# A change to a kernel

A Trainium2 kernel in Tile. Each change is traced through the code before it is run; then its result is given, and at the end why.

## The inputs

From the reference program:

~~~python
D_MODEL = 1024
BATCH = 1
SEQ = 512
DEPTH = 2
GRID_W = 64
HEAD_DIM = 64
Q_BLOCK = 128
ROPE_THETA = 10000.0
EPS = 1e-6
A_HEADS = 8
A_KV_HEADS = 2
B_HEADS = 8
B_Q_RANK = 384
B_KV_RANK = 256
B_NOPE = 64
B_ROPE = 32
B_V = 64
C_HEADS = 16
C_WIN_ROWS = 8
C_WIN_COLS = 16
D_FF = 4 * D_MODEL
A_Q = A_HEADS * HEAD_DIM
A_KV = A_KV_HEADS * HEAD_DIM
EVEN_SPLITS = (A_Q, A_Q + A_KV, A_Q + 2 * A_KV, A_Q + 2 * A_KV + B_Q_RANK,
               A_Q + 2 * A_KV + B_Q_RANK + B_KV_RANK)
EVEN_IN = A_Q + 2 * A_KV + B_Q_RANK + B_KV_RANK + B_ROPE
MIX_WIDTH = A_HEADS * HEAD_DIM + B_HEADS * B_V
C_WIDTH = C_HEADS * HEAD_DIM
N_EVEN = (DEPTH + 1) // 2
N_ODD = DEPTH // 2
kernel_name = "hybrid_gqa_mla_natten_encoder"
_drawn_inputs = setup_inputs
def setup_inputs(seed: int = 0) -> dict:
    key = jax.random.key(seed)
    ks = jax.random.split(key, 20)
    def w(k, shape, fan_in):
        return jax.random.normal(k, shape, jnp.float32) * (fan_in ** -0.5)
    def gain(k, shape):
        return 1.0 + 0.05 * jax.random.normal(k, shape, jnp.float32)
    return {
        "x": jax.random.normal(ks[0], (BATCH, SEQ, D_MODEL), jnp.float32),
        "norm_mix": gain(ks[1], (DEPTH, D_MODEL)),
        "ev_w_in": w(ks[2], (N_EVEN, D_MODEL, EVEN_IN), D_MODEL),
        "ev_a_q_norm": gain(ks[3], (N_EVEN, HEAD_DIM)),
        "ev_a_k_norm": gain(ks[4], (N_EVEN, HEAD_DIM)),
        "ev_b_q_norm": gain(ks[5], (N_EVEN, B_Q_RANK)),
        "ev_b_w_uq": w(ks[6], (N_EVEN, B_Q_RANK, B_HEADS * (B_NOPE + B_ROPE)), B_Q_RANK),
        "ev_b_kv_norm": gain(ks[7], (N_EVEN, B_KV_RANK)),
        "ev_b_w_ukv": w(ks[8], (N_EVEN, B_KV_RANK, B_HEADS * (B_NOPE + B_V)), B_KV_RANK),
        "ev_w_out": w(ks[9], (N_EVEN, MIX_WIDTH, D_MODEL), MIX_WIDTH),
        "od_w_qkv": w(ks[10], (N_ODD, D_MODEL, 3 * C_WIDTH), D_MODEL),
        "od_rpb": 0.1 * jax.random.normal(ks[11], (N_ODD, C_HEADS, 2 * C_WIN_ROWS - 1, 2 * C_WIN_COLS - 1), jnp.float32),
        "od_w_out": w(ks[12], (N_ODD, C_WIDTH, D_MODEL), C_WIDTH),
        "norm_ffn": gain(ks[13], (DEPTH, D_MODEL)),
        "ffn_w_up": w(ks[14], (DEPTH, D_MODEL, D_FF), D_MODEL),
        "ffn_w_down": w(ks[15], (DEPTH, D_FF, D_MODEL), D_FF),
        "final_norm": gain(ks[16], (D_MODEL,)),
    }
def setup_inputs(seed=0):
    import zlib
    import numpy as np
    out = dict(_drawn_inputs(seed))
    spreads = {}
    factors = {'norm_mix': 3.628,
     'ev_a_q_norm': 8.0,
     'ev_a_k_norm': 8.0,
     'ev_b_q_norm': 8.0,
     'ev_b_kv_norm': 8.0,
     'od_rpb': 7.032}
    for name, (base, spread) in spreads.items():
        noise = np.random.default_rng([zlib.crc32(name.encode()), seed]).standard_normal(out[name].shape)
        drawn = base * np.exp(spread * noise) if base else spread * noise
        out[name] = __import__('jax').numpy.asarray(drawn.astype(out[name].dtype))
    for name, factor in factors.items():
        out[name] = (out[name] * factor).astype(out[name].dtype)
    return out
~~~

## The kernel

This version passes the check below. Parts that the changes do not touch are left out, as marked.

~~~python
import math
from contextlib import ExitStack
import concourse.bass as bass
import concourse.tile as tile
from concourse import mybir
from concourse._compat import with_exitstack
F32 = mybir.dt.float32
F32R = mybir.dt.float32r
I32 = mybir.dt.int32
AF = mybir.ActivationFunctionType
ALU = mybir.AluOpType
AX = mybir.AxisListType
PSUM = bass.MemoryType.PSUM
S = 512
D = 1024
P = 128
KD = D // P
# ... lines 18 to 25 left out
def f32(ap):
    return ap.bitcast(F32)
@with_exitstack
def encoder_kernel(ctx: ExitStack, tc: tile.TileContext, ins, out, dbg=None):
    nc = tc.nc
    PE, ACT, DVE, POOL, SP = nc.tensor, nc.scalar, nc.vector, nc.gpsimd, nc.sync
    big = ctx.enter_context(tc.tile_pool(name="big", bufs=1))
    wp = ctx.enter_context(tc.tile_pool(name="wp", bufs=3))
# ... lines 34 to 38 left out
    free = list(range(NSLOT))
# ... lines 40 to 49 left out
    class Slot:
        def __init__(self, dt=F32R):
            self.i = take()[0]
            self.t = big.tile([P, 1024], dt, tag=f"a{self.i}", name=nm("a"))
        def pair(self):
            return self.t.rearrange("p (a b) -> p a b", a=2)
        def free(self):
            give(self.i)
# ... lines 58 to 63 left out
    def stb():
        return bank("t", 2)
    def ob():
        return bank("o", 1)
    def scratch(dt=F32):
        return scp.tile([P, 512], dt, tag="sc", name=nm("sc"))
    def tiny(n, dt=F32):
        return tp.tile([P, n], dt, tag=f"ti{n}", name=nm("ti"))
    def keep(shape, dt, name):
        return big.tile(shape, dt, tag=name, name=name)
# ... lines 74 to 86 left out
    w_in = ins["ev_w_in"][0]
# ... lines 88 to 118 left out
        DVE.tensor_scalar(yi, v.bitcast(I32), 1, None, op0=ALU.logical_shift_right)
# ... lines 120 to 130 left out
    def chunk(parts, nk, ncol, heads=None, eng=None, first=False):
        raw = wp.tile([P, 1024], F32, tag="raw", bufs=4, name=nm("raw"))
        r3 = raw[:, 0 : nk * ncol].rearrange("p (k n) -> p k n", k=nk)
        for lo, n, src in parts:
            dst = r3[:, :, lo : lo + n]
            if len(src.shape) == 3:
                SP.dma_start(dst, src)
            else:
                for k in range(nk):
                    SP.dma_start(dst[:, k].rearrange("p (z m) -> p z m", z=src.shape[2]), src[:, k])
        hi = wp.tile([P, 1024], F32R, tag="whi", name=nm("whi"))
# ... lines 142 to 153 stand in the diff
            r4 = r3.rearrange("p k (h e) -> p k h e", h=hn)
            for e0, n, o in ((0, na, 0), (na, nb, hn * na)):
# ... lines 156 to 175 stand in the diff
        SP.dma_start(raw[:, 0:512].rearrange("p (k n) -> p k n", k=2), rows(w, k0, 2)[:, :, c0 : c0 + 256])
        r = raw.rearrange("p (b n) -> p b n", n=P)
        POOL.tensor_tensor(r[:, 6], r[:, 0], r[:, 1], op=ALU.subtract)
        POOL.tensor_tensor(r[:, 4:6], r[:, 2:3].to_broadcast([P, 2, P]), r[:, 0:7:6], op=ALU.add)
        POOL.tensor_tensor(r[:, 7], r[:, 3], r[:, 5], op=ALU.subtract)
# ... lines 181 to 188 stand in the diff
            self.raw = {}
            self.np = nk // 2
        def number(self, kp, b):
            return 3 * kp + b if b < 3 else 3 * self.np + 4 * kp + b - 3
        def at(self, kp, b):
            q = self.number(kp, b)
            return self.slots[q // 2].t.rearrange("p (q z n) -> p q z n", q=2, z=2)[:, q % 2]
        def sums(self, kp, fill_x):
            raw, t = Slot(F32), Slot(F32)
            self.raw[kp] = raw, t
            for z in range(2):
                fill_x(2 * kp + z, raw.t[:, S * z : S * z + S])
            r, t_ = (s_.t.rearrange("p (b n) -> p b n", n=256) for s_ in (raw, t))
            POOL.tensor_tensor(t_[:, 0:2], r[:, 0:1].to_broadcast([P, 2, 256]), r[:, 1:3], op=ALU.subtract)
            POOL.tensor_tensor(t_[:, 2], r[:, 2], t_[:, 0], op=ALU.subtract)
            POOL.tensor_tensor(t_[:, 3], r[:, 3], t_[:, 2], op=ALU.subtract)
        def split(self, kp):
            for b in range(7):
                i = self.number(kp, b) // 2
                if i not in self.slots:
                    self.slots[i] = Slot()
            raw, t = self.raw.pop(kp)
            r, t_ = (s_.t.rearrange("p (b n) -> p b n", n=256) for s_ in (raw, t))
            b = 0
            while b < 7:
                q = self.number(kp, b)
                n = 2 if b in (3, 5) or (b < 2 and q % 2 == 0) else 1
                s_ = r[:, 1 + b : 1 + b + n] if b < 3 else t_[:, b - 3 : b - 3 + n]
                if n == 1:
                    d = self.at(kp, b)
                    hi, lo, s_ = d[:, 0], d[:, 1], s_[:, 0]
                else:
                    q = self.number(kp, b)
                    d = self.slots[q // 2].t.rearrange("p (q z n) -> p q z n", q=2, z=2)
                    hi, lo = d[:, :, 0], d[:, :, 1]
                ACT.activation(hi, s_, AF.Copy)
                DVE.tensor_tensor(lo, s_, f32(hi), op=ALU.subtract)
                b += n
            raw.free()
            t.free()
        def free(self):
            for s_ in self.slots.values():
                s_.free()
# ... lines 232 to 264 left out
    def product(w, k0, xk, cols, evac, banks=None, kstep=2, stride=None, eng=None):
# ... lines 266 to 275 left out
        for kk in range(0, nk, kstep):
# ... lines 277 to 280 left out
            else:
                src = rows(w, k0 + kk, n)
                parts = [(o, m, src[:, :, c : c + m]) for o, c, m in runs]
            ids.append(plan(parts, n, ncols, None, eng))
        def run():
            bk = (banks or group)(len(cols))
            def one(kk, k, j):
                hi, lo = weights(ids[kk // kstep])
                x, o, m = xk[kk + k], offs[j], cols[j][1]
                mm3(bk[j][0:m, :], hi[:, k, o : o + m], lo[:, k, o : o + m], x[:, 0, :], x[:, 1, :],
                    kk + k == 0, kk + k == nk - 1)
            for kk in range(0, nk, kstep):
                n = min(kstep, nk - kk)
                last = kk + kstep >= nk
                for a in range(len(cols) if last else n):
                    for b in range(n if last else len(cols)):
                        one(kk, *((b, a) if last else (a, b)))
                        yield MM3
                    if last:
                        evac(a, bk[a][0 : cols[a][1], :])
# ... lines 301 to 308 left out
    class Fill:
        def __init__(self):
            self.q, self.credit = [], 0.0
        def add(self, name, gen):
            self.q.append((name, gen))
        def step(self):
            try:
# ... lines 316 to 321 stand in the diff
                self.step()
            if not self.q:
                self.credit = 0.0
        def until(self, name):
            while any(n == name for n, _ in self.q):
                self.step()
            self.credit = min(self.credit, 0.0)
    fill = Fill()
    def mm3(o, wh, wl, xh, xl, first, last):
        PE.matmul(o, wh, xh, start=first, stop=False)
        PE.matmul(o, wh, xl, start=False, stop=False)
# ... lines 333 to 339 stand in the diff
        if k:
            (eng or POOL).tensor_tensor(acc, acc, sq, op=ALU.add)
    def compact_r(acc):
        b = stb()
        for i in range(4):
            PE.matmul(b[:, i : i + 1], acc[:, i * P : (i + 1) * P], ones[:, 0:1], start=True, stop=True)
# ... lines 346 to 348 left out
    def bcast_cols(col_ap, nparts, bk):
        for i in range(4):
            PE.transpose(bk[0:nparts, i * P : (i + 1) * P], col_ap(i), ident)
    X = [Slot() for _ in range(KD)]
    acc = pp.tile([P, S], F32, tag="p", name=nm("acc"))
    def make_x(k):
        b = stb()
        for j in range(4):
            o = 256 * j + P * (k % 2)
            PE.transpose(b[:, j * P : (j + 1) * P], xq[k // 2].t[:, o : o + P], ident)
# ... lines 359 to 361 left out
        ACT.activation(x3[:, 0], bt, AF.Copy, scale=g)
        DVE.scalar_tensor_tensor(x3[:, 1], bt, g, f32(x3[:, 0]), op0=ALU.mult, op1=ALU.subtract)
        DVE.tensor_copy(hT[:, k, :].rearrange("p (c r) -> p c r", r=ROWS), bt)
# ... lines 365 to 388 stand in the diff
        v = keep([P, 4 * n], F32, name)
        v3 = v.rearrange("p (i n) -> p i n", i=4)
        DVE.tensor_tensor(v3, tb[:, 0 : 4 * n].rearrange("p (i n) -> p i n", i=4),
                          r0sq.unsqueeze(2).to_broadcast([P, 4, n]), op=ALU.mult)
        DVE.tensor_scalar(v, v, 1.0, EPS, op0=ALU.mult, op1=ALU.add)
        y = rsqrt(v, 4 * n)
        DVE.tensor_tensor(v3, y.rearrange("p (i n) -> p i n", i=4),
                          r0.unsqueeze(2).to_broadcast([P, 4, n]), op=ALU.mult)
        return v3
# ... lines 398 to 404 left out
    def ind2(t):
        return cst[:, C_I2 + 2 * t : C_I2 + 2 * t + 2]
    QS = [Slot(F32) for _ in range(2)]
# ... lines 408 to 410 left out
    def rope_q(t):
        QA.append(Slot())
        src = QS[t // 2].t[:, S * (t % 2) : S * (t % 2) + S]
        if t:
            hold["rope"] = rope(src, cosA, sinA, sw16, far=True)
            return
        rt = rope(src, cosA, sinA, sw16)
        q = QA[t].pair()
        for e in range(2):
# ... lines 420 to 435 stand in the diff
    r0 = keep([P, 4], F32, "r0")
    r0sq = keep([P, 4], F32, "r0sq")
    KA = [Slot() for _ in range(2)]
    VA = Slot()
    rpA, rpB = Slot(F32), Slot(F32)
    (cosA, sinA), (cosB, sinB) = ((s_.t[:, 0:S], s_.t[:, S:]) for s_ in (rpA, rpB))
    VAv = VA.t.rearrange("p (i v e) -> p i v e", i=4, v=2)
    cqS, ckS = [], []
    hold = {}
    def ev_ka(b):
        st = stb()
        stat(b, 0, 1, ind1(4)[:, 8:10], st, 2)
        kg = scratch()
        ACT.activation(kg, b, AF.Copy, scale=gT[:, 46:47])
        rs = stats_to_tok(st, 2, "rsA")
        krot = rope(kg, cosA, sinA, sw16)
        bk = stb()
# ... lines 453 to 456 left out
        kn = scratch()
        DVE.tensor_tensor(kn, krot, bk, op=ALU.mult)
# ... lines 459 to 464 left out
    def ev_va(b):
# ... lines 466 to 470 left out
        for i in range(4):
            src = tb[:, i * P : (i + 1) * P].rearrange("p (v e) -> p v e", v=2)
# ... lines 473 to 483 left out
    sqs = [None, None]
    def stat2(z, t, last, b):
# ... lines 486 to 490 left out
        else:
            ACT.activation(sq[:, 512:1024], b, AF.Square)
            POOL.tensor_tensor(sq[:, 0:512], sq[:, 0:512], sq[:, 512:1024], op=ALU.add)
    def q_scales():
        rs = stats_to_tok(hold["stq"], 8, "rsQ")
        sc = keep([P, 4, 8], F32, "scA")
        DVE.tensor_scalar(sc, rs, -0.125, 1.0, op0=ALU.mult, op1=ALU.mult)
        hold["scA"] = sc
    mt0 = [512, 640, 0, 128, 256, 384]
# ... lines 500 to 506 stand in the diff
    load_x(0, 0)
    load_w(0)
# ... lines 509 to 537 left out
    for m in range(6):
# ... lines 539 to 544 left out
        elif m == 1:
            ev_va(banks[1])
            hold["stq"] = stb()
        else:
            ev_q(m - 2, banks[m])
    q_scales()
    rope_q(0)
    kst = Slot()
# ... lines 553 to 566 stand in the diff
        raw = scratch()[:, 0 : 32 * KD].rearrange("p (k n) -> p k n", k=KD)
        SP.dma_start(raw, rows(w_in, 0, KD)[:, :, 1408:1440])
        ACT.activation(w4[:, :, 0, :], raw, AF.Copy)
        DVE.tensor_tensor(w4[:, :, 1, :], raw, f32(w4[:, :, 0, :]), op=ALU.subtract)
        b = mmb()
        for k in range(KD):
            for z in range(2):
                PE.matmul(b[0:64, :], w4[:, k].rearrange("p z n -> p (z n)"), XP[k][:, z, :],
# ... lines 575 to 602 stand in the diff
        iq = [plan([(0, 384, rows(w_uq, 0, 2)[:, :, 384 * g : 384 * g + 384])], 2, 384, (64, 32), POOL),
              plan([(0, 384, rows(w_uq, 2, 1)[:, :, 384 * g : 384 * g + 384])], 1, 384, (64, 32), POOL)]
        iv = plan([(0, 512, rows(w_ukv, 0, 2)[:, :, 512 * g : 512 * g + 512])], 2, 512, (64, 64), POOL)
        def q_part():
            CQ = [s_.pair() for s_ in cqS]
# ... lines 608 to 630 stand in the diff
                    s_.free()
        def k_part():
            CK = [s_.pair() for s_ in ckS]
            banks = three(2)
            for m in range(2):
                for k in range(2):
                    hi, lo = (z[:, k, m * P : (m + 1) * P] for z in weights(iv))
                    mm3(banks[m], hi, lo, CK[k][:, 0, :], CK[k][:, 1, :], k == 0, k == 1)
                    yield MM3
                kn = scratch()
# ... lines 641 to 650 stand in the diff
                rpB.free()
        def v_part():
            CK = [s_.pair() for s_ in ckS]
            sB = hold["sB"]
            hi, lo = weights(iv)
            for ip in range(2):
# ... lines 657 to 659 left out
                for ii in range(2):
# ... lines 661 to 663 left out
                    for k in range(2):
                        wh, wl = hi[:, k, 256:512], lo[:, k, 256:512]
                        PE.matmul(o, CK[k][:, 0, ts], wh, start=k == 0 and ii == 0, stop=False, skip_group_check=True)
                        PE.matmul(o, CK[k][:, 0, ts], wl, start=False, stop=False, skip_group_check=True)
                        PE.matmul(o, CK[k][:, 1, ts], wh, start=False, stop=k == 1, skip_group_check=True)
                    yield 0.71
                for ii in range(2):
# ... lines 671 to 682 stand in the diff
    def out_proj(w, k0, ok, cols, name):
        def ev(j, b):
            m = cols[j]
            DVE.tensor_tensor(hT[:, m, :], hT[:, m, :], b, op=ALU.add)
        gen = product(w, k0, ok, [(P * m, P) for m in cols], ev, three if name else None)
        if name:
            fill.add(name, gen)
        else:
# ... lines 691 to 696 stand in the diff
            if i % 2 == 0:
                h["pt"] = Slot(), Slot()
            h3, l3 = (s_.t.rearrange("p (k q) -> p k q", k=4)[:, :, (i % 2) * P : (i % 2 + 1) * P] for s_ in h["pt"])
            tb = stb()
            for k in range(4):
                PE.transpose(tb[:, k * P : (k + 1) * P], p[:, k * P : (k + 1) * P], ident)
# ... lines 703 to 707 left out
        def values(h, half, pt):
# ... lines 709 to 711 left out
            for k in range(4):
                for n, m in enumerate(pt):
                    PE.matmul(o[:, 256 * half : 256 * half + 256], h["vlhs"](k), m.t[:, 256 * k : 256 * k + 256],
                              start=k == 0 and n == 0, stop=k == 3 and n == 1, skip_group_check=True)
# ... lines 716 to 730 stand in the diff
            pl = h["passes"](i)
            for n, (lh, rh) in enumerate(pl):
                PE.matmul(s, lh, rh, start=n == 0, stop=n == len(pl) - 1)
            h["done"](i)
            t = tiny(4)
# ... lines 736 to 760 stand in the diff
            if e == 0 and t < 3:
# ... lines 762 to 769 stand in the diff
                        KA[t // 2].free()
            yield dict(e=e, done=done, scale=lambda i, h=h: hold["scA"][:, i, h : h + 1],
                       passes=lambda i, q=q, k=k, e=e: [(q[:, e, i * P : (i + 1) * P], k[:, z, :]) for z in range(2)],
# ... lines 773 to 778 stand in the diff
            q, k = Q[j].pair(), K[j].pair()
            def passes(i, q=q, k=k):
# ... lines 781 to 783 left out
            def done(i, j=j):
                if i == 3:
                    Q[j].free()
                    K[j].free()
            def after(j=j):
                if j == 3:
                    for s_ in V:
# ... lines 791 to 797 stand in the diff
        yield from heads_B(1)
    count = [0]
    def step(h, i):
# ... lines 801 to 806 stand in the diff
            projB(1, True)
            out_proj(w_out, 0, ok, [3, 4, 5], "out")
            out_proj(w_out, 0, ok, [6, 7], "out")
        fill.run(1.5)
# ... lines 811 to 820 stand in the diff
        out_proj(w_out, 4, ok, [4 * c + j for j in range(4)], None)
    for s_ in O:
        s_.free()
    O.clear()
    SIZES = (6, 10, 8, 8)
    def first_product(l):
# ... lines 827 to 844 left out
        def norm():
            r = compact_r(acc)
            bk = stb()
            bcast_cols(lambda i: r[:, i : i + 1].to_broadcast([P, P]), P, bk)
            ACT.activation(rb, bk, AF.Copy)
# ... lines 850 to 898 left out
        stage, ahead, later = first_product(l)
# ... lines 900 to 922 left out
    for qr in range(8):
# ... lines 924 to 945 left out
    def rows_r1():
        r1 = keep([P, 4], F32, "r1")
        DVE.tensor_copy(r1, compact_r(acc))
        bk = stb()
# ... lines 950 to 954 left out
    def projC(t):
        def ev(j, b):
            d = PC[t]
            n_ = scratch()
            if j == 0:
                for to, fr, m in ((64, 0, 448), (0, 448, 64)):
                    DVE.scalar_tensor_tensor(n_[:, to : to + m], b[:, fr : fr + m], 0.125,
                                             hold["rb"][:, fr : fr + m], op0=ALU.mult, op1=ALU.mult)
                d["Q"] = Slot()
# ... lines 964 to 981 stand in the diff
    def valuesC(g, banks):
        ids = [plan([(0, 256, rows(w_qkv, kk, 4)[:, :, 2 * D + 256 * g : 2 * D + 256 * g + 256])], 4, 256)
               for kk in (0, 4)]
        def run():
            bk = banks()
            VC[g] = []
            def one(c, k, i):
                hi, lo = (w[:, k, :] for w in weights(ids[c]))
                o = bk[i // 2][:, 256 * (i % 2) : 256 * (i % 2) + 256]
                x = XP[4 * c + k][:, :, i * P : (i + 1) * P]
                first = c == 0 and k == 0 and i % 2 == 0
                PE.matmul(o, x[:, 0], hi, start=first, stop=False, skip_group_check=True)
                PE.matmul(o, x[:, 0], lo, start=False, stop=False, skip_group_check=True)
                PE.matmul(o, x[:, 1], hi, start=False, stop=c == 1 and k == 3, skip_group_check=True)
            for k in range(4):
                for i in range(4):
                    one(0, k, i)
                    yield 0.355
            for i in range(4):
                for k in range(4):
                    one(1, k, i)
                    yield 0.355
                if i % 2:
                    VC[g].append(Slot())
                    v = VC[g][-1].t.rearrange("p (i h e) -> p i h e", i=2, h=4)
                    for ii in range(2):
# ... lines 1008 to 1015 stand in the diff
        def unit(h, u, s, first):
            d, e = h["d"], h["e"]
            q, k = d["Q"].pair(), d["K"][e].pair()
# ... lines 1019 to 1021 left out
            else:
                lh = q[:, e, 0:128]
# ... lines 1024 to 1045 stand in the diff
        def keep_split(h, b, c0, lo):
            pth, ptl = h["pt"]
            ACT.activation(pth.t[:, lo : lo + 448], b[:, c0 : c0 + 448], AF.Copy)
            DVE.tensor_tensor(ptl.t[:, lo : lo + 448], b[:, c0 : c0 + 448], f32(pth.t[:, lo : lo + 448]),
                              op=ALU.subtract)
        def finish(h):
# ... lines 1052 to 1054 left out
            first = True
            for kt, lo, n, q0 in [(1, 640, 256, 64), (0, 448, 192, 0), (2, 0, 256, 192), (3, 256, 192, 320)]:
                for z, m in enumerate(h["pt"]):
                    PE.matmul(o[:, q0 : q0 + n], vv[kt // 2][:, kt % 2, h["n"] % 4, :], m.t[:, lo : lo + n],
                              start=first, stop=kt == 3 and z == 1, skip_group_check=True)
# ... lines 1060 to 1077 stand in the diff
            keep_split(h, T2, 0, 0)
            h["d"]["K"][h["e"]].free()
            if h["e"]:
                h["d"]["Q"].free()
        for n in range(16):
# ... lines 1083 to 1107 stand in the diff
        if n == 2:
            for k in range(KD):
# ... lines 1110 to 1114 left out
    for t in range(1, 8):
        fill.add(f"c{t}", projC(t))
# ... lines 1117 to 1133 stand in the diff
        out_proj(w_out1, 6, ok, [4 * c + j for j in range(4)], None)
    for s_ in O:
        s_.free()
    O.clear()
    def last_mlp(l):
        stage, ahead, later = first_product(l)
# ... lines 1140 to 1145 left out
        def add(j, c, b):
            DVE.tensor_tensor(half(j, c), half(j, c), b, op=ALU.add)
# ... lines 1148 to 1154 left out
        def last_half(j):
# ... lines 1156 to 1163 left out
            dst = ov[16 * j : 16 * j + 16]
# ... lines 1165 to 1228 left out
        cos, sin = np.zeros((P, S), np.float32), np.zeros((P, S), np.float32)
# ... lines 1230 to 1264 left out
~~~

## The check

Each version is built for the chip and then run in the instruction-level simulator with its race detector on. The run must end, and the outputs must be finite and agree with the reference within bounds. A version can fail by a data race, a semaphore race, a deadlock, NaN or inf, wrong values, a read of memory that it has not written, or a refusal by the build. The simulator fills memory that was never written with NaN and refuses most reads of bytes that still belong to an earlier tile. Tile gives a tile its slot at its first write; tiles of one tag take their slots in the order in which the code first writes them, while other ready work may be reordered; a deadlock over slots is found when the kernel is built. The race detector takes semaphore waits and drains, with what follows from them, as order. Queue order serves between TensorE's matmuls and transposes, except in the row-tile case below; on another engine it does not order a compute instruction's write after an earlier compute instruction's read, whatever the distance. It also counts as data races, when nothing orders them, two engines on one PSUM bank and 32-partition quadrant, reads included; two matmuls from different row tiles of one tiling mode into one bank and quadrant; and two Pool instructions in which different Q7 cores both read or both write the same 16 partitions, the cores being counted from each operand's start partition. A wait on an engine's compute instruction covers its earlier compute instructions. Most reads of SBUF or PSUM bytes last written under another tensor's name are refused, padding included.

## Change 1, to the kernel above

~~~diff
--- before.py
+++ after.py
@@ -142,12 +142,15 @@
         lo_ = wp.tile([P, 1024], F32R, tag="wlo", name=nm("wlo"))
         m = nk * ncol
         v = lambda t: t[:, 0:m].rearrange("p (k n) -> p k n", k=nk)
+        lows = []
+        def low(to, src, high):
+            lows.append(lambda: (eng or DVE).tensor_tensor(to, src, f32(high), op=ALU.subtract))
         if heads is None:
             if first:
                 DVE.tensor_copy(hi[:, 0:m], raw[:, 0:m])
             else:
                 ACT.activation(hi[:, 0:m], raw[:, 0:m], AF.Copy)
-            (eng or DVE).tensor_tensor(lo_[:, 0:m], raw[:, 0:m], f32(hi[:, 0:m]), op=ALU.subtract)
+            low(lo_[:, 0:m], raw[:, 0:m], hi[:, 0:m])
         else:
             na, nb = heads
             hn = ncol // (na + nb)
@@ -156,20 +159,44 @@
                 z = [v(t)[:, :, o : o + hn * n].rearrange("p k (h e) -> p k h e", h=hn) for t in (hi, lo_)]
                 src = r4[:, :, :, e0 : e0 + n]
                 ACT.activation(z[0], src, AF.Copy)
-                (eng or DVE).tensor_tensor(z[1], src, f32(z[0]), op=ALU.subtract)
-        return v(hi), v(lo_)
+                low(z[1], src, z[0])
+        return v(hi), v(lo_), lows
     def rows(w, k0, nk):
         return w[k0 * P : (k0 + nk) * P, :].rearrange("(k p) n -> p k n", p=P)
-    asked, ready = [], []
+    asked, ready, low_parts = [], [], []
     AHEAD = 2
     def plan(*spec, make=None):
         asked.append((make or chunk, spec))
         return len(asked) - 1
-    def weights(i):
-        while len(ready) < min(i + AHEAD + 1, len(asked)):
+    def weights(i, ahead=AHEAD):
+        while len(ready) < min(i + ahead + 1, len(asked)):
             make, spec = asked[len(ready)]
-            ready.append(make(*spec))
+            hi, lo, lows = make(*spec)
+            ready.append((hi, lo))
+            low_parts.append(lows)
+            give_low(len(ready) - fixed[0])
+        give_low(i + 1)
         return ready[i]
+    fixed = [0]
+    given = [0]
+    def give_low(n):
+        while given[0] < n:
+            for z in low_parts[given[0]]:
+                z()
+            given[0] += 1
+    put_off = []
+    def soon(z):
+        if fixed[0]:
+            put_off.append(z)
+        else:
+            z()
+    def catch_up():
+        todo, put_off[:] = list(put_off), []
+        for z in todo:
+            z()
+    def finish_off():
+        while put_off:
+            catch_up()
     SEVEN = [(0, 0), (2, 2), (4, 5), (3, 3), (5, 4), (6, 1), (1, 6)]
     def seven_chunk(w, k0, c0):
         raw = wp.tile([P, 1024], F32, tag="raw", bufs=4, name=nm("raw"))
@@ -181,8 +208,8 @@
         hi = wp.tile([P, 1024], F32R, tag="whi", name=nm("whi"))
         lo = wp.tile([P, 1024], F32R, tag="wlo", name=nm("wlo"))
         ACT.activation(hi[:, 0:896], raw[:, 128:1024], AF.Copy)
-        DVE.tensor_tensor(lo[:, 0:896], raw[:, 128:1024], f32(hi[:, 0:896]), op=ALU.subtract)
-        return hi, lo
+        return hi, lo, [lambda: DVE.tensor_tensor(lo[:, 0:896], raw[:, 128:1024], f32(hi[:, 0:896]),
+                                                  op=ALU.subtract)]
     class Seven:
         def __init__(self, nk):
             self.slots = {}
@@ -316,6 +343,7 @@
                 self.credit -= next(self.q[0][1])
             except StopIteration:
                 self.q.pop(0)
+                finish_off()
         def run(self, us):
             self.credit += us
             while self.q and self.credit > 0:
@@ -333,7 +361,8 @@
         PE.matmul(o, wl, xh, start=False, stop=last)
     def split_g(src, g, dst):
         ACT.activation(dst[:, 0, :], src, AF.Copy, scale=g)
-        DVE.scalar_tensor_tensor(dst[:, 1, :], src, g, f32(dst[:, 0, :]), op0=ALU.mult, op1=ALU.subtract)
+        soon(lambda: DVE.scalar_tensor_tensor(dst[:, 1, :], src, g, f32(dst[:, 0, :]), op0=ALU.mult,
+                                              op1=ALU.subtract))
     def sumsq_acc(k, acc, eng=None):
         sq = acc if k == 0 else scratch()
         ACT.activation(sq, hT[:, k, :], AF.Square)
@@ -365,24 +394,31 @@
     XP = [s_.pair() for s_ in X]
     sw16 = [q ^ 16 for q in range(32)]
     sw8 = [q ^ 8 for q in range(32)]
-    def rope(src, cos, sin, mask, n=P, far=False):
+    def rope(src, cos, sin, mask, n=P, far=False, then=None):
         sh = scratch()
         if far:
             q = mask[0]
             for b in range(0, n, q):
                 SP.dma_start(sh[b : b + q, :], src[b ^ q : (b ^ q) + q, :])
+            c = scratch()
+            POOL.tensor_tensor(c[0:n, :], src[0:n, :], cos[0:n, :], op=ALU.mult)
+            return c, sh
         else:
             DVE.stream_shuffle(sh[0:n, :], src[0:n, :], mask)
         c = scratch()
         POOL.tensor_tensor(c[0:n, :], src[0:n, :], cos[0:n, :], op=ALU.mult)
-        (POOL if far else DVE).tensor_tensor(sh[0:n, :], sh[0:n, :], sin[0:n, :], op=ALU.mult)
-        if far:
-            return c, sh
-        DVE.tensor_tensor(c[0:n, :], c[0:n, :], sh[0:n, :], op=ALU.add)
+        DVE.tensor_tensor(sh[0:n, :], sh[0:n, :], sin[0:n, :], op=ALU.mult)
+        def add():
+            DVE.tensor_tensor(c[0:n, :], c[0:n, :], sh[0:n, :], op=ALU.add)
+            if then:
+                then(c)
+        soon(add)
         return c
     def stats_to_tok(bk, n, name):
         st = scratch()
         ACT.activation(st[0:n, :], bk[0:n, :], AF.Copy)
+        return tok_scales(st, n, name)
+    def tok_scales(st, n, name):
         tb = stb()
         for i in range(4):
             PE.transpose(tb[:, i * n : (i + 1) * n], st[0:n, i * P : (i + 1) * P], ident[0:n, 0:n])
@@ -420,16 +456,21 @@
             a, z = 64 * e, 64 * (1 - e)
             ACT.activation(q[a : a + 64, e, :], rt[a : a + 64, :], AF.Copy)
             DVE.tensor_tensor(q[z : z + 64, e, :], rt[a : a + 64, :], f32(q[a : a + 64, e, :]), op=ALU.subtract)
+    def sin_q():
+        sh = hold["rope"][1]
+        POOL.tensor_tensor(sh, sh, sinA, op=ALU.mult)
     def sum_q(t):
         q = QA[t].pair()
         rt, sh = hold["rope"]
         DVE.tensor_tensor(rt, rt, sh, op=ALU.add)
         lo = scratch(F32R)
         ACT.activation(q[:, 0, :], rt, AF.Copy)
-        DVE.tensor_tensor(lo, rt, f32(q[:, 0, :]), op=ALU.subtract)
-        SP.dma_start(f32(q[0:64, 1, :]), f32(q[64:128, 0, :]))
-        SP.dma_start(f32(q[64:128, 1, :]), f32(lo[64:128, :]))
-        SP.dma_start(f32(q[64:128, 0, :]), f32(lo[0:64, :]))
+        def low():
+            DVE.tensor_tensor(lo, rt, f32(q[:, 0, :]), op=ALU.subtract)
+            SP.dma_start(f32(q[0:64, 1, :]), f32(q[64:128, 0, :]))
+            SP.dma_start(f32(q[64:128, 1, :]), f32(lo[64:128, :]))
+            SP.dma_start(f32(q[64:128, 0, :]), f32(lo[0:64, :]))
+        soon(low)
         if t == 3:
             for s_ in QS + [rpA]:
                 s_.free()
@@ -500,7 +541,10 @@
     banks = [mmb() for _ in range(3)] + [sbk(), sbk(), ob()]
     W = {}
     def load_w(k):
-        W[k] = chunk([(0, 768, rows(w_in, k, 1)[:, :, 0:768])], 1, 768, first=k == 0)
+        hi, lo, lows = chunk([(0, 768, rows(w_in, k, 1)[:, :, 0:768])], 1, 768, first=k == 0)
+        for z in lows:
+            z()
+        W[k] = hi, lo
     def use_w(k, m):
         hi, lo = (z[:, 0, mt0[m] : mt0[m] + P] for z in W[k])
         mm3(banks[m], hi, lo, XP[k][:, 0, :], XP[k][:, 1, :], k == 0, k == KD - 1)
@@ -553,14 +597,17 @@
     def ev_kr(b):
         kc, kl = scratch(), scratch()
         ACT.activation(kl[0:32, :], b[32:64, :], AF.Copy)
-        DVE.tensor_tensor(kc[0:32, :], b[0:32, :], kl[0:32, :], op=ALU.add)
-        kr = rope(kc, cosB, sinB, sw8, 32)
-        bk = stb()
-        bcast_cols(lambda i: r0[:, i : i + 1].to_broadcast([P, 32]), 32, bk)
-        DVE.tensor_tensor(kr[0:32, :], kr[0:32, :], bk[0:32, :], op=ALU.mult)
-        kp = kst.pair()
-        ACT.activation(kp[0:32, 0, :], kr[0:32, :], AF.Copy)
-        DVE.tensor_tensor(kp[0:32, 1, :], kr[0:32, :], f32(kp[0:32, 0, :]), op=ALU.subtract)
+        def add():
+            DVE.tensor_tensor(kc[0:32, :], b[0:32, :], kl[0:32, :], op=ALU.add)
+            rope(kc, cosB, sinB, sw8, 32, then=end)
+        def end(kr):
+            bk = stb()
+            bcast_cols(lambda i: r0[:, i : i + 1].to_broadcast([P, 32]), 32, bk)
+            DVE.tensor_tensor(kr[0:32, :], kr[0:32, :], bk[0:32, :], op=ALU.mult)
+            kp = kst.pair()
+            ACT.activation(kp[0:32, 0, :], kr[0:32, :], AF.Copy)
+            soon(lambda: DVE.tensor_tensor(kp[0:32, 1, :], kr[0:32, :], f32(kp[0:32, 0, :]), op=ALU.subtract))
+        soon(add)
     def rotary_key():
         w = Slot()
         w4 = w.t[:, 0 : 64 * KD].rearrange("p (k z n) -> p k z n", k=KD, z=2)
@@ -575,28 +622,43 @@
                           start=k == 0 and z == 0, stop=k == KD - 1 and z == 1)
             yield 0.46
         w.free()
-        ev_kr(b)
-    def latents():
-        b = stb()
-        for z in range(2):
-            PE.matmul(b[0:2, :], ind2(z), sqs[z].t[:, 0:512], start=z == 0, stop=z == 1)
-        sB = stats_to_tok(b, 2, "rsB")
-        for z in range(2):
-            sqs[z].free()
-        scB = keep([P, 4], F32, "scB")
-        DVE.tensor_scalar(scB, sB[:, :, 0], -(96.0 ** -0.5), 1.0, op0=ALU.mult, op1=ALU.mult)
-        bk = stb()
-        bcast_cols(lambda i: sB[:, i, 1:2].to_broadcast([P, P]), P, bk)
-        hold["skvb"] = Slot(F32)
-        ACT.activation(hold["skvb"].t[:, 0:512], bk, AF.Copy)
-        hold["sB"], hold["scB"] = sB, scB
         for s_ in X:
             s_.free()
-        yield 1.5
+        ev_kr(b)
+    def beside(gen, pieces):
+        for n, us in enumerate(gen):
+            if n in pieces:
+                pieces[n]()
+            yield us
+    def latents():
+        st = []
+        def sums():
+            b = stb()
+            for z in range(2):
+                PE.matmul(b[0:2, :], ind2(z), sqs[z].t[:, 0:512], start=z == 0, stop=z == 1)
+            st.append(scratch())
+            ACT.activation(st[0][0:2, :], b[0:2, :], AF.Copy)
+            for z in range(2):
+                sqs[z].free()
+        def chain():
+            sB = tok_scales(st[0], 2, "rsB")
+            scB = keep([P, 4], F32, "scB")
+            DVE.tensor_scalar(scB, sB[:, :, 0], -(96.0 ** -0.5), 1.0, op0=ALU.mult, op1=ALU.mult)
+            hold["sB"], hold["scB"] = sB, scB
+        def spread():
+            sB = hold["sB"]
+            bk = stb()
+            bcast_cols(lambda i: sB[:, i, 1:2].to_broadcast([P, P]), P, bk)
+            hold["skvb"] = Slot(F32)
+            ACT.activation(hold["skvb"].t[:, 0:512], bk, AF.Copy)
+        return {0: sums, 3: chain, 7: spread}
     w_uq, w_ukv = ins["ev_b_w_uq"][0], ins["ev_b_w_ukv"][0]
-    def split(src, dst):
+    def split(src, dst, then=lambda: None):
+        def low():
+            DVE.tensor_tensor(dst[:, 1, :], src, f32(dst[:, 0, :]), op=ALU.subtract)
+            then()
         ACT.activation(dst[:, 0, :], src, AF.Copy)
-        DVE.tensor_tensor(dst[:, 1, :], src, f32(dst[:, 0, :]), op=ALU.subtract)
+        soon(low)
     QKV = [dict(Q=[], K=[], V=[]) for _ in range(2)]
     def projB(g, last):
         Q, K, V = (QKV[g][z] for z in "QKV")
@@ -608,23 +670,23 @@
             banks = three(3)
             for m in (2, 0, 1):
                 for k in range(3):
-                    hi, lo = (z[:, k % 2, m * P : (m + 1) * P] for z in weights(iq[k // 2]))
+                    hi, lo = (z[:, k % 2, m * P : (m + 1) * P] for z in weights(iq[k // 2], AHEAD - k // 2))
                     mm3(banks[m], hi, lo, CQ[k][:, 0, :], CQ[k][:, 1, :], k == 0, k == 2)
                     yield MM3
                 if m == 2:
                     qc = scratch()
                     ACT.activation(qc, banks[2], AF.Copy)
-                    qr = rope(qc, cosB, sinB, sw8)
                     stg = Slot()
-                    split(qr, stg.pair())
+                    soon(lambda: rope(qc, cosB, sinB, sw8, then=lambda qr: split(qr, stg.pair())))
                 else:
                     Q.extend(Slot() for _ in range(2))
                     qa, qb = Q[2 * m].pair(), Q[2 * m + 1].pair()
-                    split(banks[m], qa)
-                    SP.dma_start(f32(qb[0:64, :, :]), f32(qa[64:128, :, :]))
-                    for e, q in enumerate((qa, qb)):
-                        j = 2 * m + e
-                        SP.dma_start(f32(q[64:96, :, :]), f32(stg.pair()[32 * j : 32 * j + 32, :, :]))
+                    def down(qa=qa, qb=qb):
+                        SP.dma_start(f32(qb[0:64, :, :]), f32(qa[64:128, :, :]))
+                    split(banks[m], qa, down)
+            finish_off()
+            for j in range(4):
+                SP.dma_start(f32(Q[j].pair()[64:96, :, :]), f32(stg.pair()[32 * j : 32 * j + 32, :, :]))
             stg.free()
             if last:
                 for s_ in cqS:
@@ -641,10 +703,12 @@
                 DVE.tensor_tensor(kn, banks[m], hold["skvb"].t[:, 0:512], op=ALU.mult)
                 K.extend(Slot() for _ in range(2))
                 ka, kb = K[2 * m].pair(), K[2 * m + 1].pair()
-                split(kn, ka)
-                SP.dma_start(f32(kb[0:64, :, :]), f32(ka[64:128, :, :]))
-                for k_ in (ka, kb):
-                    SP.dma_start(f32(k_[64:96, :, :]), f32(kst.pair()[0:32, :, :]))
+                def down(ka=ka, kb=kb):
+                    SP.dma_start(f32(kb[0:64, :, :]), f32(ka[64:128, :, :]))
+                    for k_ in (ka, kb):
+                        SP.dma_start(f32(k_[64:96, :, :]), f32(kst.pair()[0:32, :, :]))
+                split(kn, ka, down)
+            finish_off()
             if last:
                 kst.free()
                 hold["skvb"].free()
@@ -671,12 +735,13 @@
                     i = 2 * ip + ii
                     src = b[:, 256 * ii : 256 * ii + 256].rearrange("p (h e) -> p h e", h=4)
                     ACT.activation(v[:, ii, :, 0:64], src, AF.Copy, scale=sB[:, i, 1:2])
-                    DVE.scalar_tensor_tensor(v[:, ii, :, 64:128], src, sB[:, i, 1:2], f32(v[:, ii, :, 0:64]),
-                                             op0=ALU.mult, op1=ALU.subtract)
+                    soon(lambda v=v, ii=ii, i=i, src=src: DVE.scalar_tensor_tensor(
+                        v[:, ii, :, 64:128], src, sB[:, i, 1:2], f32(v[:, ii, :, 0:64]), op0=ALU.mult,
+                        op1=ALU.subtract))
             if last:
                 for s_ in ckS:
                     s_.free()
-        fill.add(f"q{g}", q_part())
+        fill.add(f"q{g}", q_part() if last else beside(q_part(), latents()))
         fill.add(f"k{g}", k_part())
         fill.add(f"v{g}", v_part())
     w_out = ins["ev_w_out"][0]
@@ -691,6 +756,20 @@
             for _ in gen:
                 pass
     O = []
+    def fold(o, e):
+        if e == 0:
+            hold["pair"] = scratch()
+        a, c, pair = 64 * e, scratch(), hold["pair"]
+        ACT.activation(c[0:64, :], o[64:128, :], AF.Copy)
+        def add():
+            DVE.tensor_tensor(pair[a : a + 64, :], o[0:64, :], c[0:64, :], op=ALU.add)
+            if e:
+                O.append(Slot())
+                split(pair, O[-1].pair())
+        soon(add)
+    def fixed_order():
+        return tc.manual_schedule(engines={mybir.EngineType.PE, mybir.EngineType.Activation, mybir.EngineType.DVE,
+                                           mybir.EngineType.Pool})
     def attend(heads, step):
         late_t, late_v = [], []
         def transpose(h, i, p):
@@ -716,15 +795,7 @@
             for s_ in pt:
                 s_.free()
             if half:
-                a = 64 * h["e"]
-                if h["e"] == 0:
-                    hold["pair"] = scratch()
-                c = scratch()
-                ACT.activation(c[0:64, :], o[64:128, :], AF.Copy)
-                DVE.tensor_tensor(hold["pair"][a : a + 64, :], o[0:64, :], c[0:64, :], op=ALU.add)
-                if h["e"]:
-                    O.append(Slot())
-                    split(hold["pair"], O[-1].pair())
+                fold(o, h["e"])
                 h["after"]()
         def scores(h, i):
             s = sbk()
@@ -736,25 +807,34 @@
             p = pp.tile([P, 512], F32, tag="p", name=nm("p"))
             DVE.tensor_tensor_reduce(p, s, zeros.to_broadcast([P, S]), op0=ALU.add, op1=ALU.min, scale=h["scale"](i),
                                      scalar=3e38, accum_out=t[:, 1:2])
-            ACT.activation(p, p, AF.Exp, bias=t[:, 1:2], scale=-1.0, accum_out=t[:, 2:3])
+            return p, t
+        def norm(p, t):
             DVE.reciprocal(t[:, 3:4], t[:, 2:3])
             POOL.tensor_scalar(p, p, t[:, 3:4], 1.0, op0=ALU.mult, op1=ALU.mult)
-            return p
+        last = None
         for h in heads:
             for i in range(4):
                 ripe = list(late_v)
-                p = scores(h, i)
+                p, t = scores(h, i)
+                if last:
+                    norm(*last)
+                catch_up()
                 if len(late_t) == 3:
                     transpose(*late_t.pop(0))
+                ACT.activation(p, p, AF.Exp, bias=t[:, 1:2], scale=-1.0, accum_out=t[:, 2:3])
+                last = p, t
                 late_t.append((h, i, p))
                 if ripe:
                     values(*late_v.pop(0))
                 step(h, i)
+        norm(*last)
         for x in late_t:
             transpose(*x)
             while late_v:
                 values(*late_v.pop(0))
+            catch_up()
             fill.run(1.5)
+        finish_off()
     def heads_A():
         for h in range(8):
             t, e, kv = h // 2, h % 2, h // 4
@@ -762,8 +842,11 @@
                 rope_q(t + 1)
             q, k = QA[t].pair(), KA[kv].pair()
             def done(i, t=t, e=e):
-                if e == 0 and t < 3 and i == 2:
-                    sum_q(t + 1)
+                if t < 3 and (e, i) in ((0, 2), (1, 0)):
+                    if e:
+                        sum_q(t + 1)
+                    else:
+                        sin_q()
                 if i == 3 and e:
                     QA[t].free()
                     if t % 2:
@@ -773,6 +856,7 @@
                        vlhs=lambda kt, kv=kv: VAv[:, kt, kv, :], after=VA.free if h == 7 else lambda: None)
     def heads_B(g):
         fill.until(f"v{g}")
+        finish_off()
         Q, K, V = (QKV[g][z] for z in "QKV")
         vv = [s_.t.rearrange("p (i h e) -> p i h e", i=2, h=4) for s_ in V]
         for j in range(4):
@@ -791,7 +875,7 @@
                         s_.free()
             yield dict(e=j % 2, done=done, after=after, scale=lambda i: hold["scB"][:, i : i + 1], passes=passes,
                        vlhs=lambda kt, j=j: vv[kt // 2][:, kt % 2, j, :])
-    rate = {"A": 1.5, 0: 1.5, 1: 0.75}
+    LEAD = 6.0
     def all_heads():
         yield from heads_A()
         yield from heads_B(0)
@@ -801,6 +885,7 @@
         n = count[0]
         count[0] += 1
         if n == 35:
+            finish_off()
             ok = [s_.pair() for s_ in O]
             assert len(ok) == 4
             out_proj(w_out, 0, ok, [0, 1, 2], "out")
@@ -811,10 +896,15 @@
     fill.add("z", product(w_in, 0, XP, tiles(768, 384), ev_cq, three))
     fill.add("z", product(w_in, 0, XP, tiles(1152, 256), ev_ckv, three, eng=POOL))
     fill.add("z", rotary_key())
-    fill.add("z", latents())
     projB(0, False)
-    attend(all_heads(), step)
-    fill.until("out")
+    with fixed_order():
+        fixed[0] = 1
+        fill.run(LEAD)
+        attend(all_heads(), step)
+        fill.until("out")
+        finish_off()
+        give_low(len(ready))
+        fixed[0] = 0
     ok = [s_.pair() for s_ in O[4:]]
     flip[0] = 1
     for c in range(2):
@@ -964,18 +1054,21 @@
                 q = d["Q"].pair()
                 lo = scratch(F32R)
                 ACT.activation(q[:, 0, :], n_, AF.Copy)
-                DVE.tensor_tensor(lo, n_, f32(q[:, 0, :]), op=ALU.subtract)
-                SP.dma_start(f32(q[0:64, 1, :]), f32(q[64:128, 0, :]))
-                SP.dma_start(f32(q[64:128, 1, :]), f32(lo[64:128, :]))
-                SP.dma_start(f32(q[64:128, 0, :]), f32(lo[0:64, :]))
+                def low():
+                    DVE.tensor_tensor(lo, n_, f32(q[:, 0, :]), op=ALU.subtract)
+                    SP.dma_start(f32(q[0:64, 1, :]), f32(q[64:128, 0, :]))
+                    SP.dma_start(f32(q[64:128, 1, :]), f32(lo[64:128, :]))
+                    SP.dma_start(f32(q[64:128, 0, :]), f32(lo[0:64, :]))
+                soon(low)
             else:
                 DVE.tensor_tensor(n_, b, hold["rb"], op=ALU.mult)
                 d["K"] = [Slot(), Slot()]
                 ka, kb = (s_.pair() for s_ in d["K"])
-                split(n_, ka)
-                for z in range(2):
-                    POOL.dma_start(f32(kb[64 * z : 64 * z + 64, :, :]), f32(ka[64:128, :, :]))
-                POOL.dma_start(f32(ka[64:128, :, :]), f32(ka[0:64, :, :]))
+                def lay_out():
+                    for z in range(2):
+                        SP.dma_start(f32(kb[64 * z : 64 * z + 64, :, :]), f32(ka[64:128, :, :]))
+                    SP.dma_start(f32(ka[64:128, :, :]), f32(ka[0:64, :, :]))
+                split(n_, ka, lay_out)
         return product(w_qkv, 0, XP, [(D * z + P * t, P) for z in range(2)], ev,
                        lambda n: [mmb() for _ in range(n)], kstep=4, stride=D)
     VC = {}
@@ -1008,8 +1101,8 @@
                         src = bk[i // 2][:, 256 * ii : 256 * ii + 256].rearrange("p (h e) -> p h e", h=4)
                         r = hold["r1"][:, i - 1 + ii : i + ii]
                         ACT.activation(v[:, ii, :, 0:64], src, AF.Copy, scale=r)
-                        DVE.scalar_tensor_tensor(v[:, ii, :, 64:128], src, r, f32(v[:, ii, :, 0:64]),
-                                                 op0=ALU.mult, op1=ALU.subtract)
+                        soon(lambda v=v, ii=ii, src=src, r=r: DVE.scalar_tensor_tensor(
+                            v[:, ii, :, 64:128], src, r, f32(v[:, ii, :, 0:64]), op0=ALU.mult, op1=ALU.subtract))
         return run()
     def attend_C(step):
         late = [None]
@@ -1024,22 +1117,23 @@
                 rh = [k[:, z, :].rearrange("p (a b) -> p a b", b=128)[:, 0:4:3, :] for z in range(2)]
             for n in range(2):
                 PE.matmul(s, lh, rh[n], start=first and n == 0, stop=n == 1, skip_group_check=True)
-        def weigh(h, u, s):
+        def least(h, u, s):
             tt = tiny(4)
             pt2 = pp.tile([P, 512], F32, tag="p", name=nm("p"))
-            sp, p = pt2[:, 0:256], pt2[:, 256:512]
-            DVE.tensor_tensor_reduce(sp, s, h["bias"][:, 0 if u < 3 else 1, :], op0=ALU.add, op1=ALU.min,
+            DVE.tensor_tensor_reduce(pt2[:, 0:256], s, h["bias"][:, 0 if u < 3 else 1, :], op0=ALU.add, op1=ALU.min,
                                      scale=-1.0, scalar=3e38, accum_out=tt[:, 0:1])
-            ACT.activation(p, sp, AF.Exp, bias=tt[:, 0:1], scale=-1.0, accum_out=tt[:, 1:2])
+            h[u] = pt2[:, 256:512]
+            return pt2, tt
+        def weigh(pt2, tt):
+            ACT.activation(pt2[:, 256:512], pt2[:, 0:256], AF.Exp, bias=tt[:, 0:1], scale=-1.0, accum_out=tt[:, 1:2])
+        def norm(pt2, tt):
             DVE.reciprocal(tt[:, 2:3], tt[:, 1:2])
-            POOL.tensor_scalar(p, p, tt[:, 2:3], 1.0, op0=ALU.mult, op1=ALU.mult)
-            return p
+            POOL.tensor_scalar(pt2[:, 256:512], pt2[:, 256:512], tt[:, 2:3], 1.0, op0=ALU.mult, op1=ALU.mult)
         def scores(h, us):
             sb = sbk()
             for n, u in enumerate(us):
                 unit(h, u, sb[:, 256 * n : 256 * n + 256], n == 0)
-            for n, u in enumerate(us):
-                h[u] = weigh(h, u, sb[:, 256 * n : 256 * n + 256])
+            return [least(h, u, sb[:, 256 * n : 256 * n + 256]) for n, u in enumerate(us)]
         def flip_(h, b, parts, lo):
             for col, u, z in parts:
                 PE.transpose(b[:, col : col + 128], h[u][:, 128 * z : 128 * z + 128], ident)
@@ -1060,18 +1154,10 @@
                     first = False
             for s_ in h["pt"]:
                 s_.free()
-            if e == 0:
-                hold["pair"] = scratch()
-            elif h["n"] % 4 == 3:
+            if h["n"] % 4 == 3:
                 for s_ in VC[h["n"] // 4]:
                     s_.free()
-            c = scratch()
-            a = 64 * e
-            ACT.activation(c[0:64, :], o[64:128, :], AF.Copy)
-            DVE.tensor_tensor(hold["pair"][a : a + 64, :], o[0:64, :], c[0:64, :], op=ALU.add)
-            if e:
-                O.append(Slot())
-                split(hold["pair"], O[-1].pair())
+            fold(o, e)
         def second(h):
             T2 = stb()
             flip_(h, T2, [(384, 3, 1), (0, 1, 1), (128, 2, 0), (256, 2, 1)], 0)
@@ -1083,25 +1169,40 @@
             t, e = n // 2, n % 2
             if e == 0:
                 fill.until(f"c{t}")
+                finish_off()
             h = dict(d=PC[t], e=e, n=n)
             h["bias"] = scp.tile([P, 2, 256], F32, tag="bias", bufs=2, name=nm("bias"))
             SP.dma_start(h["bias"], bx[n].rearrange("t q k -> q t k"))
-            scores(h, (3, 0))
+            w = scores(h, (3, 0))
+            catch_up()
             if late[0]:
                 second(late[0])
-            step(n, 0)
+            for x in w:
+                weigh(*x)
+            step(n, 0, 0.4)
+            for x in w:
+                norm(*x)
+            step(n, 0, 0.6)
             if late[0]:
                 finish(late[0])
-            scores(h, (1, 2))
-            step(n, 1)
+            w = scores(h, (1, 2))
+            catch_up()
+            for x in w:
+                weigh(*x)
+            step(n, 1, 0.4)
+            for x in w:
+                norm(*x)
+            step(n, 1, 0.6)
             h["pt"] = Slot(), Slot()
             T1 = stb()
             flip_(h, T1, [(0, 3, 0), (128, 0, 0), (256, 0, 1), (384, 1, 0)], 448)
             keep_split(h, T1, 64, 448)
-            step(n, 2)
+            catch_up()
+            step(n, 2, 1.0)
             late[0] = h
         second(late[0])
         finish(late[0])
+        finish_off()
     first = valuesC(0, lambda: [sbk(), sbk()])
     second = projC(0)
     for n, _ in enumerate(first):
@@ -1117,17 +1218,23 @@
         if t in (2, 4, 6):
             fill.add(f"c{t}", valuesC(t // 2, lambda: [mmb(), mmb()]))
     w_out1 = ins["od_w_out"][0]
-    def step(n, z):
-        if n == 13 and z == 0:
+    def step(n, z, part):
+        if n == 13 and z == 0 and part < 0.5:
+            finish_off()
             for s_ in X:
                 s_.free()
             ok = [s_.pair() for s_ in O]
             assert len(ok) == 6
             for cols in ([0, 1, 2], [3, 4, 5], [6, 7]):
                 out_proj(w_out1, 0, ok, cols, "out")
-        fill.run(3.4 if n < 4 else 2.85 if n < 13 else 4.0)
-    attend_C(step)
-    fill.until("out")
+        fill.run((3.4 if n < 4 else 2.85 if n < 13 else 4.0) * part)
+    with fixed_order():
+        fixed[0] = 1
+        attend_C(step)
+        fill.until("out")
+        finish_off()
+        give_low(len(ready))
+        fixed[0] = 0
     ok = [s_.pair() for s_ in O[6:]]
     flip[0] = 1
     for c in range(2):
~~~

### Trace

1. Hunks, in order.
- `chunk`/`seven_chunk` return their low-half subtractions (tags `raw`, `whi`, `wlo`) as closures. `weights` gets `ahead`, `give_low` and `low_parts`; `soon`, `catch_up` and `finish_off` are a postponing queue.
- `Fill.step` ends each generator with `finish_off()`.
- `split_g`, `rope` and `stats_to_tok` are changed; `sin_q` is split off `rope_q`; the low half of `sum_q` is postponed.
- `load_w` runs its lows. `ev_kr` becomes a chain; `X` is freed in `rotary_key`; `latents` becomes three pieces beside `q_part`.
- `split` takes `then`; `q_part`, `k_part` and `v_part` postpone work.
- `fold`, `fixed_order` and a reordered `attend` come next, with `manual_schedule` on four engines.
- `projC`, `valuesC` and `attend_C` postpone; K copies move from POOL to SP; `step` gets `part`.

2. Weight ring. `whi` comes from `wp`, bufs=3. `weights(i)` makes chunks up to i+2, which is three live. Could a chunk need the slot of one still to be read, now that order is fixed? In `q_part`, m runs 2,0,1 and k runs 0,1,2, so iq0, iq0, iq1, then iq0 again. With ahead 2, iq1 would make iq0+3, which takes iq0's slot while later PE instructions still read it. The new call is `weights(iq[k // 2], AHEAD - k // 2)`: at iq1 ahead is 1, limit iq0+2. `k_part` and `v_part` stay on iv. `product` visits ids in ascending order, since its last block has one id. `valuesC` does c=0, then c=1. The ring holds.

3. Lows of weights. With `fixed[0]`=1, after making chunk n `give_low(len(ready) - 1)` leaves only the newest. `give_low(i + 1)` precedes `return ready[i]`, so `lo` of chunk i is written before its first matmul. Writes of `wlo` stay in chunk order. `raw` has four buffers and one extra is held. At the region's end `give_low(len(ready))` empties the list. `load_w` calls its own lows.

4. Closures in loops. Does one see a changed variable? `q_part`'s rotary lambda captures `qc` and `stg`, each assigned once. `down` binds qa, qb or ka, kb by defaults. The `v_part` lambda binds v, ii, i, src; `valuesC` binds v, ii, src, r. `fold` takes `pair` before queueing. Those in `projC.ev`, `split` and `sum_q` are locals of a single call. All sound.

5. Values used before a postponed producer. `rope` returns c before its add when fixed. Callers: `ev_ka` and `rope_q(0)` run with fixed 0, so `soon` runs at once. `q_part` and `ev_kr` use `then`. The far form returns (c, sh) with sh unmultiplied: `sin_q` runs at (e,i)=(0,2), `sum_q` at (1,0), once each for t+1=1,2,3. The low part runs in the `catch_up` of that same iteration, before QA[t+1] is read. sinA is read by `sin_q` before `sum_q(3)` frees rpA.

6. Slots freed under a postponed access. `rotary_key` frees X before `ev_kr`, whose chain touches kc, kl, r0, rpB and kst only. The chain is add, add/end, low; `finish_off` loops until the list is empty at StopIteration. `q_part` calls `finish_off()` before the stg copies and `stg.free()`. Q's partitions 64..95 are overwritten after `down` has copied 64..127 away. `k_part` finishes before freeing kst and skvb. `v_part` frees ckS, which it reads by PE only. n=13 calls `finish_off()` before freeing X.

7. `latents` pieces. `q_part` yields 9 times, n=0..8. At 0 `sums` reads sqs and frees them; at 3 `chain` gives sB, scB; at 7 `spread` gives skvb. `k_part` starts later, and `heads_B(0)` waits for v0. Every use follows.

8. PSUM sources read late. Fold: ACT reads o[64:128], and DVE's add reading o[0:64] is queued. Tag `o` has one bank; the next `values` writes at the earliest in the next iteration, after `catch_up`. The tail loop also calls `catch_up` after `values`. `attend_C`'s `finish` is followed by `scores` and `catch_up`. For `q_part`, three banks are held until the generator's end. `valuesC` ends in `finish_off`. Different quadrants of a bank may be accessed together, by the Trainium skill's PSUM page, and the bank dependency remains.

9. Counts. Head 7, i=3 is step 31; it is transposed at step 34, its value product runs at 35 before `step`, and the queue is flushed there: add, then `O.append`, giving 4. In C, head 11 is finished at n=12, so at n=13, z=0 O has 6. The test `part < 0.5` fires once. Budgets are 0.4+0.6 and 1.0 of the old ones. By n=13, 12·3.4+27·2.85=117.8 has been granted; c1..c7 need 7·16 MM3 plus 96·0.355≈34. Read at 512 columns three times, MM3 is near 0.65, so about 107. X is finished with.

10. Normalisation. In `attend`, `norm(*last)` runs one step late; p is transposed three steps later, and the tail runs the last norm first. In `attend_C` the norms of (3,0) and (1,2) precede T1. `second(late)` reads units normalised in the previous head. No stale probability is read.

11. Fixed-order cycles. Can DVE wait for a slot only a later DVE instruction frees? `least` for a new head holds new 3,0 beside old 3,1,2. If pp were short, the freeing accesses are PE transposes in `second`, which do not need the new minima; T2's predecessor T1 was read earlier. In A the fourth p behaves likewise. Scratch first writes sit at their traced place: pair is first written in the queued add. Live ones are pair, c, rt, sh, lo, plus the fill's few. The bufs of `sc` and `tiny` are in lines left out, so that total cannot be formed.

12. Pool. `sin_q` and the norms start all operands at partition 0, so each core keeps its own partitions. Moving K copies to SP changes the queue only; plain same-dtype copies are legal there, and the copy kb←ka precedes the overwrite of ka[64:128] through a tracked dependency.

13. Weighing. No fault follows from the printed lines. The riskiest access is `q_part` returning to iq0 in fixed order, closed by `AHEAD - k // 2`. Next is the late read of bank `o`, closed by `catch_up` before the following `values`. The residual risk is a slot cycle in scratch or tiny tiles under `manual_schedule`. The forecast is a pass.

Verdict before the run: it passes the check (chance of passing: 77 in 100).

### Result

The version passed the check.

## Why change 1 passed

A near version deadlocked:

~~~text
DeadlockException: Deadlock detected!
Tile a_523_2271 (needed by I-2276, InstDMACopy from kernel.py::709) is waiting for a slot of tag 'a4' of pool 'big' (bufs=1); all of that tag's slots are held by a_472_2056.
Tile whi_476_2076 (needed by I-2078, InstActivation from kernel.py::152) is waiting for a slot of tag 'whi' of pool 'wp' (bufs=3); all of that tag's slots are held by whi_430_1867, whi_444_1937, whi_466_2034.
Tile raw_651_2856 (needed by I-2857, InstDMACopy from kernel.py::137) is waiting for a slot of tag 'raw' of pool 'wp' (bufs=4); all of that tag's slots are held by raw_475_2074, raw_504_2196, raw_543_2364, raw_564_2462.
[cut]
~~~

From that version to this one:

~~~diff
--- before.py
+++ after.py
@@ -169,6 +169,6 @@
         asked.append((make or chunk, spec))
         return len(asked) - 1
-    def weights(i):
-        while len(ready) < min(i + AHEAD + 1, len(asked)):
+    def weights(i, ahead=AHEAD):
+        while len(ready) < min(i + ahead + 1, len(asked)):
             make, spec = asked[len(ready)]
             hi, lo, lows = make(*spec)
@@ -671,5 +671,5 @@
             for m in (2, 0, 1):
                 for k in range(3):
-                    hi, lo = (z[:, k % 2, m * P : (m + 1) * P] for z in weights(iq[k // 2]))
+                    hi, lo = (z[:, k % 2, m * P : (m + 1) * P] for z in weights(iq[k // 2], AHEAD - k // 2))
                     mm3(banks[m], hi, lo, CQ[k][:, 0, :], CQ[k][:, 1, :], k == 0, k == 2)
                     yield MM3
~~~

The fragile place is `q_part` under `manual_schedule`. Its loops `for m in (2, 0, 1)` and `for k in range(3)` ask for iq0, iq0, iq1 and then return to iq0 twice more. Tag `whi` has three slots, and `plan` puts iv right after iq1.

With a fixed lookahead of 2, `weights(iq[1])` makes chunks up to iq0+3 in `projB(1, True)`, where the chunks of the next `out_proj` are planned after iv; in `projB(0, False)` iv is the last chunk asked for. That fourth chunk needs the slot of iq0, whose last matmuls are traced later. The code now passes `AHEAD - k // 2`. At iq1 the lookahead is 1, the loop stops at iq0+2, and the three live chunks fill the ring exactly. `k_part` moves on only after iq0 and iq1 are finished.

The near version lacks only this argument. Its message has `whi_476_2076`, needed by an `InstActivation`, waiting with all three `whi` slots held. Likely `whi_430_1867` is iq0 and the waiting tile is iq0+3. In fixed order the activation blocks ACT, so later `AF.Exp` work cannot run. PE work that needs later ACT work stands before the last reads of iq0, which closes the cycle. The waits on `a4` and `raw` are likely consequences.

The deciding rule comes from the code and the message: in a fixed order, a slot's release must not lie behind the write that needs it, on one engine or through work that needs that write.

On a chip. No chip run of this version is shown, and a pass in the simulator leaves that open.

The trace in hindsight. The forecast was right. Step 2 decided it: it ran the order iq0, iq0, iq1, iq0, found that lookahead 2 reaches iq0+3, and closed it with the changed argument.

Step 1 says `sin_q` is split off `rope_q`; the multiply it takes over stood in the far form of `rope`.

Step 6 is false at "touches kc, kl, r0, rpB and kst only". The `ev_kr` chain also reads PSUM through `b[0:32, :]`, takes a bank with `bk = stb()`, and uses the scratch tiles `sh` and `c`.

Step 9 guesses "MM3 is near 0.65", a value that is not printed; its 117.8 recounts correctly. Steps 8 and 13 rest on a `catch_up` before every following `values`, which the tail loop does not give. By step 9's own timing, the fold of head 14 is queued in the last iteration, after its `catch_up`, and the tail's first `values` comes before the next one. Unless the fill flushes the queue in between, bank `o` is asked for again before the add is issued; that add can still run, since DVE is not waiting for the new product. Step 11 could not total `sc` and `tiny`, whose counts are left out. The pass settles that no slot cycle over them stops this build.

To carry over. When a lookahead over a slot ring is put under a fixed engine order, find every consumer that returns to an earlier chunk and check that the furthest chunk made before its last read still fits the tag's `bufs`.
